# A change to a kernel

A Trainium2 kernel in Tile. Each change is traced through the code before it is run; then its result is given, and at the end why.

## The inputs

From the reference program:

~~~python
D_MODEL = 1024
BATCH = 1
SEQ = 1024
DEPTH = 2
DEC_BATCH = 8
DEC_SEQ = 1
PAST_LEN = 8192
PAGE_SIZE = 128
N_MIXERS = 2
N_LRU = (DEPTH + 1) // 2
N_CMOD = DEPTH // 2
D_RNN = D_MODEL
N_RG_BLOCKS = 4
RG_BLOCK = D_RNN // N_RG_BLOCKS
RG_C = 8.0
LRU_CONV = 4
D_CONV = D_MODEL
CMOD_CONV = 31
D_FF = 3 * D_MODEL
FFN_CONV = 3
N_MEM = 256
XA_HEADS = 4
XA_HEAD_DIM = D_MODEL // XA_HEADS
EPS = 1e-6
kernel_name = "hybrid_rglru_conformer_convffn_step"
_first_inputs = setup_inputs
_narrow_inputs = setup_inputs
~~~

The reference program's inputs, by name, type and shape:

~~~text
x_prompt: float32 [1, 1024, 1024]
x_sample: float32 [8, 1, 1024]
state_lru_h: float32 [1, 8, 1024]
state_lru_conv: float32 [1, 8, 3, 1024]
state_cmod_conv: float32 [1, 8, 30, 1024]
state_ffn_conv: float32 [2, 8, 2, 3072]
cache_mem_k: float32 [2, 8, 256, 4, 256]
cache_mem_v: float32 [2, 8, 256, 4, 256]
mem_prompt: float32 [1, 256, 1024]
norm_mix: float32 [2, 1024]
norm_xa: float32 [2, 1024]
norm_ffn: float32 [2, 1024]
norm_final: float32 [1024]
lru_w_in: float32 [1, 1024, 2048]
lru_conv_w: float32 [1, 4, 1024]
lru_conv_b: float32 [1, 1024]
lru_wa: float32 [1, 4, 256, 256]
lru_ba: float32 [1, 1024]
lru_wx: float32 [1, 4, 256, 256]
lru_bx: float32 [1, 1024]
lru_lambda: float32 [1, 1024]
lru_w_out: float32 [1, 1024, 1024]
cm_w_pw1: float32 [1, 1024, 2048]
cm_b_pw1: float32 [1, 2048]
cm_dw_w: float32 [1, 31, 1024]
cm_dw_b: float32 [1, 1024]
cm_ln_g: float32 [1, 1024]
cm_ln_b: float32 [1, 1024]
cm_w_pw2: float32 [1, 1024, 1024]
mem_norm: float32 [2, 1024]
xa_w_q: float32 [2, 1024, 1024]
xa_w_kv: float32 [2, 1024, 2048]
xa_w_o: float32 [2, 1024, 1024]
ffn_w_up: float32 [2, 1024, 6144]
ffn_conv_w: float32 [2, 3, 3072]
ffn_conv_b: float32 [2, 3072]
ffn_w_down: float32 [2, 3072, 1024]
~~~

## The kernel

This version passes the check below. Parts that the changes do not touch are left out, as marked.

~~~python
from contextlib import ExitStack
import concourse.bass as bass
import concourse.tile as tile
from concourse import mybir
from concourse.masks import make_identity
from concourse._compat import with_exitstack
F32 = mybir.dt.float32
F32R = mybir.dt.float32r
AF = mybir.ActivationFunctionType
ALU = mybir.AluOpType
AX = mybir.AxisListType
PSUM = bass.MemoryType.PSUM
P = 128
D = 1024
KD = 8
NP = 1024
NS = 8
T = NP + NS
CH = 344
NCH = 3
NMEM = 256
# ... lines 22 to 24 left out
ISQ = HD ** -0.5
PASSES = ((0, 0), (0, 1), (1, 0))
GS = 4
NVT = 4
JS = tuple(range(8))
JP = (4, 5, 6, 7)
DW = (6, 3)
SKEW = 1
# ... lines 33 to 38 stand in the diff
NPART = 3
LOOK = 2
RAHEAD = 1
@with_exitstack
def hybrid_step(
    ctx: ExitStack,
    tc: tile.TileContext,
    x_cols, mem_cols, cols_m, cols_a, cols_b, cols_f, cols_c, taps_,
    state_lru_conv, state_cmod_conv, state_ffn_conv, cache_mem_k, cache_mem_v,
    w_kv, w_in, w_gate, w_lout, w_q, w_o, w_up, w_down, w_pw1, w_pw2,
    y_cols, o_lru_h_p, o_lru_conv_p, o_cm_p, o_ffn_p, o_mem_k, o_mem_v,
    o_lru_h_s, o_lru_conv_s, o_cm_s, o_ffn_s,
):
    nc = tc.nc
    ctx.enter_context(tc.manual_schedule())
    V, S, G, PE = nc.vector, nc.scalar, nc.gpsimd, nc.tensor
    cp = ctx.enter_context(tc.tile_pool(name="cp", bufs=1))
    sp = ctx.enter_context(tc.tile_pool(name="sp", bufs=NSLOT))
    wp = ctx.enter_context(tc.tile_pool(name="wp", bufs=1))
# ... lines 58 to 62 left out
        return f"{s}_{uid[0]}"
    def const(shape, name):
        return cp.tile(shape, F32, tag=name, name=name)
    def dram(shape, name):
        return dp.tile(shape, F32, tag=name, name=name)
    def slot(name, shape=None, dt=F32):
        return sp.tile(shape or [P, T], dt, tag="s", name=nm(name))
    def small(name, shape, big=False):
        return sp.tile(shape, F32, tag="mb" if big else "m", name=nm(name), bufs=3 if big else 10)
    def mmt():
        return pp.tile([P, NCH, 512], F32, tag="mm", name=nm("mm"))
    def aux():
        return pp.tile([P, 512], F32, tag="aux", name=nm("aux"))
    def v3(t):
        return t.rearrange("p (c t) -> p c t", c=NCH)
    def act(out, in_, func=AF.Copy, **kw):
        return S.activation(out=out, in_=in_, func=func, **kw)
    def tt(e, out, a, b, op):
        return e.tensor_tensor(out=out, in0=a, in1=b, op=op)
    def stt(out, a, sc, b, op0=ALU.mult, op1=ALU.add, **kw):
        return V.scalar_tensor_tensor(out=out, in0=a, scalar=sc, in1=b, op0=op0, op1=op1, **kw)
    def bc(ap, axis, shape):
        return ap.unsqueeze(axis).to_broadcast(shape)
    def f32(ap):
        return ap.bitcast(F32)
    ident = const([P, P], "ident")
    make_identity(nc, ident)
    diag = const([P, 32], "diag")
    V.tensor_reduce(out=diag, in_=ident.rearrange("p (t c) -> p c t", t=4), axis=AX.X, op=ALU.add)
    zero = const([P, 32], "zero")
    G.memset(zero, 0.0)
    ones = const([P, P], "ones")
    G.memset(ones, 1.0)
    ones_mean = const([P, P], "ones_mean")
# ... lines 97 to 102 stand in the diff
        h, l = parts
        if scale is None:
            act(h, src)
            tt(V, l, src, f32(h), ALU.subtract)
        else:
            act(h, src, scale=scale)
            stt(l, src, scale, f32(h), ALU.mult, ALU.subtract)
    def parts_of(name, src, e=None):
        h, l = part_tiles(name, list(src.shape))
        act(h, src)
        tt(e or V, l, src, f32(h), ALU.subtract)
        return (h, l)
    order = []
    def w_cols(key, src, nk=KD, n=P):
        order.append((key, [P, nk, n], src))
    def w_kvs(l):
        for cc in range(4):
            for kp in range(4):
                w_cols(("kv", l, cc, kp), w_kv[l, kp, cc], 2, 512)
# ... lines 122 to 124 left out
    for o in LRU_ORDER:
        i = int(o[1])
        if o[0] == "g":
            order.append((("gates", i), [P, 2, 2, 256], w_gate[i]))
# ... lines 129 to 136 left out
    def w_ffn(l):
        for gi in range(24 // GS):
            for t in range(gi * GS, gi * GS + GS):
                w_cols(("up", l, t), w_up[l, 0, t])
                w_cols(("up", l, 24 + t), w_up[l, 0, 24 + t])
            for m2 in range(4):
                w_cols(("dn", l, gi, m2), w_down[l, gi, m2], GS, 256)
# ... lines 144 to 155 left out
    def load_raw(n):
        while wstate["raw"] < min(n, len(order)):
            key, shape, src = order[wstate["raw"]]
            t = wp.tile(shape, F32, tag="w", name=nm("w"), bufs=NRAW)
            nc.sync.dma_start(out=t, in_=src)
            wraw.append(t)
            wstate["raw"] += 1
    def prep(n):
        while wstate["made"] < min(wstate["cur"] + n, len(order)):
            i = wstate["made"]
            load_raw(i + 1 + RAHEAD)
            h = wp.tile(order[i][1], F32R, tag="wh", name=nm("wh"), bufs=NPART)
            l = wp.tile(order[i][1], F32R, tag="wl", name=nm("wl"), bufs=NPART)
            act(h, wraw[i])
            wmade.append((h, l))
            wstate["made"] += 1
        prep_low(n)
    def prep_low(n):
        while wstate["low"] < min(wstate["made"], wstate["cur"] + max(n - wstate["skew"], 1)):
            i = wstate["low"]
            h, l = wmade[i]
            tt(wstate["eng"], l, wraw[i], f32(h), ALU.subtract)
            wraw[i] = None
            wstate["low"] += 1
    def getw(key, look=LOOK):
        i = wstate["cur"]
        assert order[i][0] == key, (order[i][0], key)
        prep(1 + look)
        wstate["cur"] += 1
        return wmade[i]
    bg = []
# ... lines 187 to 200 stand in the diff
        mms(ps, w, xs, range(len(xs)), range(NCH), hooks)
    def table(name, src, rows):
        t = const([P, KD, sum(n for _, n in rows)], name)
        off, r = {}, 0
        for key, n in rows:
            off[key] = r
            r += n
        return t, off, lambda: G.dma_start(out=t, in_=src)
    colM = const([P, KD, 2], "colM")
    colA, offA, load_a = table("colA", cols_a, _ROWS_A)
    colB, offB, load_b = table("colB", cols_b, _ROWS_B)
    def ca(key, m, i=0, n=1):
        return colA[:, m, offA[key] + i:offA[key] + i + n]
    def cb_(key, m, i=0, n=1):
        return colB[:, m, offB[key] + i:offB[key] + i + n]
    def load_mem(mem, t):
# ... lines 217 to 222 stand in the diff
    load_mem(mem, 1)
    load_raw(NRAW)
    load_a()
    xt = []
    def x_load():
        t = slot("x")
        nc.sync.dma_start(out=t, in_=x_cols[len(xt)])
        xt.append(t)
    mrs = const([P, 2], "mrs")
    def mem_stats():
# ... lines 233 to 235 left out
        tt(V, sq[0], sq[0], sq[1], ALU.add)
        acc = slot("macc", [P, NMEM])
        V.tensor_reduce(out=acc, in_=sq[0].rearrange("p k t -> p t k"), axis=AX.X, op=ALU.add)
        def rest():
            a = aux()
            for t in range(2):
                PE.matmul(a[:, t:t + 1], acc[:, t * P:(t + 1) * P], ones_mean[:, 0:1], start=True, stop=True)
            act(mrs, a[:, 0:2], AF.Sqrt, bias=eps_t)
            V.reciprocal(out=mrs, in_=mrs)
        return rest
    kvd = [dram([NH, P, D], f"kvd{l}") for l in range(2)]
    class KV:
        pass
    def kv_start(l, mem):
        kv = KV()
        kv.l = l
        kv.memg = []
        kv.t = {}
# ... lines 254 to 262 stand in the diff
        ps = mmt()
        if cc % 2 == 0:
            kv.t[cc // 2] = [slot("kvtok", [P, D]) for _ in range(2)]
        for kp in range(4):
            w = getw(("kv", kv.l, cc, kp))
            for k in (2 * kp, 2 * kp + 1):
                for t in range(2):
                    for n, (wi, xi) in enumerate(PASSES):
                        PE.matmul(ps[:, t, :], kv.memg[k // 4][xi][:, k % 4, t * P:(t + 1) * P], w[wi][:, k % 2, :],
                                  start=(k == 0 and n == 0), stop=(k == KD - 1 and n == len(PASSES) - 1))
            if kp < len(hooks):
                hooks[kp]()
        dst = kv.t[cc // 2]
        for t in range(2):
            act(dst[t][:, (cc % 2) * 512:(cc % 2 + 1) * 512], ps[:, t, :], scale=mrs[:, t:t + 1])
        if cc % 2 == 1:
            o = (o_mem_k if cc < 2 else o_mem_v)[kv.l, 0].rearrange("m h d -> m (h d)")
            for t in range(2):
                G.dma_start(out=o[t * P:(t + 1) * P, :], in_=dst[t])
                if cc == 3:
                    G.dma_start(out=kvd[kv.l][:, :, 512 + t * 256:512 + (t + 1) * 256].rearrange("h p c -> p h c"),
                                in_=dst[t].rearrange("p (h c) -> p h c", h=NH))
    def kv_kt(kv):
        kts = {}
        def unit(hf, m):
            if m == 0:
                kts[hf] = slot("KT", [P, 4, NMEM])
            a = aux()
            for d in range(2):
                for t in range(2):
                    c0 = (hf * 4 + m + d) * P
                    PE.transpose(a[:, d * 256 + t * P:d * 256 + (t + 1) * P], kv.t[0][t][:, c0:c0 + P], ident)
            V.tensor_copy(kts[hf][:, m:m + 2, :], a.rearrange("p (d t) -> p d t", d=2))
            if m == 2:
                G.dma_start(out=kvd[kv.l][2 * hf:2 * hf + 2, :, 0:512].rearrange("h p c -> p h c"),
                            in_=kts[hf].rearrange("p (h d) m -> p h (d m)", h=2))
        return [lambda hf=hf, m=m: unit(hf, m) for hf in range(2) for m in (0, 2)]
# ... lines 300 to 304 left out
    def norm_tile(st, m, xm, g):
        if m == 0:
            st["acc"] = slot("acc")
            act(st["acc"], xm, AF.Square)
        else:
            q = slot("sq")
            act(q, xm, AF.Square)
            tt(G, st["acc"], st["acc"], q, ALU.add)
        if g is None:
            return None
        parts = part_tiles("xg")
# ... lines 316 to 363 stand in the diff
                held[1](held[0], r.t)
            fin(ps, r.t)
            pump(2 if i < len(todo) - 1 else 0)
        return r.t
    xd = [x_cols] + [dram([KD, P, T], f"xd{i}") for i in range(1, 5)]
    def spill(i, m, xm):
        S.dma_start(out=xd[i][m], in_=xm)
# ... lines 371 to 374 left out
    st = {}
    xg = []
    def x_tile(m):
        xg.append(norm_tile(st, m, xt[m], ca("mix", m, 0)))
    ms = []
    kv_cols(kv0, 0, [lambda: (x_load(), ms.append(mem_stats())), x_load, lambda: (x_load(), ms[0]())])
    kv_cols(kv0, 1, [lambda: (x_tile(0), x_load(), x_load()), lambda: (x_tile(1), x_load()),
                     lambda: (x_tile(2), x_load()), x_load])
    load_b()
    kt = kv_kt(kv0)
    kv_cols(kv0, 2, [lambda: x_tile(3), lambda: (x_tile(4), kt[0]()), lambda: (x_tile(5), kt[1]()),
                     lambda: (x_tile(6), kt[2]())])
    kv_cols(kv0, 3, [lambda: (x_tile(7), kt[3]())])
    c8 = const([P, 2, KD], "c8")
    lam = colA[:, :, offA["lam"]]
    sc_ = const([P, 6, KD], "sc_")
    act(sc_[:, 0, :], lam, AF.Abs)
    act(sc_[:, 1, :], sc_[:, 0, :], AF.Exp, scale=-1.0)
    V.tensor_scalar(out=sc_[:, 2, :], in0=sc_[:, 1, :], scalar1=1.0, scalar2=None, op0=ALU.add)
    act(sc_[:, 3, :], sc_[:, 2, :], AF.Ln)
    V.tensor_scalar(out=sc_[:, 4, :], in0=sc_[:, 2, :], scalar1=-1.0, scalar2=None, op0=ALU.add)
    tt(V, sc_[:, 4, :], sc_[:, 1, :], sc_[:, 4, :], ALU.subtract)
    V.reciprocal(out=sc_[:, 5, :], in_=sc_[:, 2, :])
    tt(V, sc_[:, 4, :], sc_[:, 4, :], sc_[:, 5, :], ALU.mult)
    tt(V, sc_[:, 3, :], sc_[:, 3, :], sc_[:, 4, :], ALU.add)
    V.tensor_scalar(out=sc_[:, 5, :], in0=lam, scalar1=-1.0, scalar2=0.0, op0=ALU.mult, op1=ALU.max)
    tt(V, sc_[:, 3, :], sc_[:, 3, :], sc_[:, 5, :], ALU.add)
    V.tensor_scalar(out=c8[:, 0, :], in0=sc_[:, 3, :], scalar1=8.0, scalar2=None, op0=ALU.mult)
    V.tensor_scalar(out=c8[:, 1, :], in0=sc_[:, 3, :], scalar1=-8.0, scalar2=None, op0=ALU.mult)
    lru_s = const([P, KD, NS], "lru_s")
    tmp = slot("tmp", [P, KD, NS, 3])
    tt(V, tmp, colA[:, :, offA["stc"]:offA["stc"] + 24].rearrange("p m (b t) -> p m b t", t=3),
       bc(colA[:, :, offA["cw"]:offA["cw"] + 3], 2, [P, KD, NS, 3]), ALU.mult)
    V.tensor_reduce(out=lru_s, in_=tmp, axis=AX.X, op=ALU.add)
# ... lines 409 to 418 left out
        def fin(ps, rstd, mid=None):
# ... lines 420 to 430 left out
    def gate_hooks(b):
        w = getw(("gates", b), look=0)
        hk = {}
# ... lines 434 to 444 left out
    def lru_chain(b):
        js = (2 * b, 2 * b + 1)
        a, a2 = {}, {}
        def one():
            for j in js:
# ... lines 450 to 453 left out
                th = sgm[(0, j)]
# ... lines 455 to 458 left out
        def two():
            for j in js:
                th = sgm[(0, j)]
# ... lines 462 to 477 left out
    def gate_fin(j):
        def fin(ps, rstd, mid=None):
            g = slot("gate")
            tt(V, v3(g), ps[:, :, 0:CH], v3(rstd), ALU.mult)
# ... lines 482 to 484 left out
            def rest():
                tt(V, g, g, yl[j], ALU.mult)
                op[j] = parts_of("op", g)
            late.append(rest)
        return fin
    wstate["skew"] = 1
    rstd = lead(st, [(("r0", xg), rec_fin(0)), (("r1", xg), rec_fin(1))])
    o = [n for n in LRU_ORDER[2:]]
    pieces = []
    while o:
        n = o.pop(0)
        w = getw(n)
        hk, blk = None, None
        if o and o[0][0] == "g":
            blk = int(o.pop(0)[1])
            hk = gate_hooks(blk)
        if len(pieces) == 1:
            hk = hk or {}
            hk.setdefault(0, []).append(pieces.pop(0))
        ps = mmt()
        step(ps, w, xg, hk)
        prep(1 + LOOK)
        def mid():
# ... lines 508 to 510 left out
            if blk is not None:
                pieces.extend(lru_chain(blk))
                pieces.pop(0)()
        (rec_fin if n[0] == "r" else gate_fin)(int(n[1]))(ps, rstd, mid)
    flush()
    def out_proj(key, ops, g, src, dst, done=(), hooks={}, pair=None):
        st = {}
        xg = []
# ... lines 519 to 529 stand in the diff
            else:
                ps = mmt()
                step(ps, getw(key + (m,)), ops, hooks.get(m))
            xm = xs[m]
            tt(V, v3(xm), ps[:, :, 0:CH], v3(xm), ALU.add)
            xg.append(norm_tile(st, m, xm, g(m)))
            spill(dst, m, xm)
            if m + 2 < KD:
                xs.append(reload(src, m + 2))
        return st, xg
    wstate["skew"] = 0
    st, xg = out_proj(("lout",), [op[j] for j in range(8)], lambda m: cb_("xa", m, 0), 0, 1)
    def cols_to_rows(stash, n, name):
        r = slot(name, [n, D])
        for g in range(2):
            a = aux()
            for i in range(4):
                PE.transpose(a[0:n, i * P:(i + 1) * P], stash[:, 4 * g + i, :], ident)
            act(r[:, g * 512:(g + 1) * 512], a[0:n, :])
        return r
    def lru_states():
        r = cols_to_rows(lstash, 20, "lrows")
        G.dma_start(out=o_lru_conv_p[0, 0], in_=r[0:3, :])
        G.dma_start(out=o_lru_conv_s[0, :, 2, :], in_=r[3:11, :])
        G.dma_start(out=o_lru_h_p[0], in_=r[11:12, :])
        G.dma_start(out=o_lru_h_s[0], in_=r[12:20, :])
        G.dma_start(out=o_lru_conv_s[0, :, 0:2, :], in_=state_lru_conv[0, :, 1:3, :])
    pm = const([P, 2, NS, 32], "pm")
    G.memset(pm, 0.0)
    def attention(l, st, xg, g_next, src, dst, hooks=None):
        qd = dram([NS, NH, HD], f"qd{l}")
        od = dram([4, P, NP], f"od{l}")
        q, q8, o = {}, {}, {}
        osm = small("osm", [P, KD, NS])
        class Head:
            def __init__(self, h):
                self.h = h
                self.raw = kv_head(l, h)
                self.mx, self.p, self.PT, self.x2 = {}, {}, {}, {}
            def KVh(self):
                self.kv = part_tiles("kvp", [P, D])
                act(self.kv[0], self.raw)
            def KVl(self):
                tt(V, self.kv[1], self.raw, f32(self.kv[0]), ALU.subtract)
# ... lines 574 to 598 left out
            def T(self, i):
# ... lines 600 to 614 left out
                    o[m] = slot("of", [P, NP]) if spilled else part_tiles("o")
# ... lines 616 to 694 left out
            def X6(self):
                h = self.h
                a = aux()
                for d in range(2):
                    PE.transpose(a[:, d * P:(d + 1) * P], self.os[:, d * P:(d + 1) * P], ident)
                av = a[:, 0:256].rearrange("p (d g r) -> p d g r", d=2, g=4)[:, :, :, 0:2]
                V.tensor_copy(osm[:, 2 * h:2 * h + 2, :].rearrange("p d (r g) -> p d g r", g=4), av)
        def q_fin(m):
            def fin(ps, rstd):
                t = slot("qf")
                tt(V, v3(t), ps[:, :, 0:CH], v3(rstd), ALU.mult)
                q8[m] = small("q8", [P, NS])
                V.tensor_copy(q8[m], t[:, NP:T])
                hi, lo = q[m] = part_tiles("q")
                act(hi, t)
                if m % 2 and m > 1:
                    H[m // 2].KVl()
                tt(V, lo, t, f32(hi), ALU.subtract)
            return fin
        H = {}
        def merge(*ds):
            out = {}
            for d in ds:
                for k, v in d.items():
                    out.setdefault(k, []).extend(v)
            return out
        def hooksA(h):
            f = H[h]
            hk = {2: [lambda: f.S(0)], 3: [lambda: f.S(1)], 4: [lambda: f.N(0), lambda: f.S(2)],
                  5: [lambda: f.N(1), lambda: f.T(0), lambda: f.X2k(0)], 6: [lambda: f.S(3), lambda: f.N(2)],
                  7: [lambda: f.T(1), lambda: f.N(3)]}
            if h >= 1:
                e = H[h - 1]
                hk = merge({2: [e.X3]}, hk, {5: [e.X5a]})
            return hk
        def hooksB(h):
            f = H[h]
            hk = {0: [lambda: H.update({h + 1: Head(h + 1)})], 1: [f.X1, lambda: f.X2q(0)], 2: [lambda: f.T(2)],
                  3: [lambda: f.Vp(0, 0), lambda: f.X2a(4)], 4: [lambda: f.T(3), lambda: f.Vp(1, 0), lambda: f.X2b(0, 0)],
                  5: [lambda: f.Vp(0, 1), lambda: f.X2b(0, 1)],
                  6: [lambda: f.Vp(1, 1), lambda: f.X2b(4, 0), lambda: H[h + 1].KVh()],
                  7: [lambda: f.X2b(4, 1)]}
            if h >= 1:
                e = H[h - 1]
                hk = merge({3: [e.X4]}, hk, {5: [e.X5b], 6: [e.X6]})
            if h == 2:
# ... lines 741 to 747 stand in the diff
            w = getw(("q", l, m), look=LOOK if m < 2 else 0)
            h = m // 2 - 1
            hk = {}
            if h >= 0:
# ... lines 752 to 761 stand in the diff
                q_fin(0)(held, r.t)
            q_fin(m)(ps, r.t)
        f, e = H[3], H[2]
        raws = [slot("oraw") for m in range(4)]
        def o_load(m):
            nc.sync.dma_start(out=raws[m][:, 0:NP], in_=od[m])
        def o_hi(m):
            o[m] = ops[m] = part_tiles("o")
            act(o[m][0][:, 0:NP], raws[m][:, 0:NP])
        def o_lo(m):
            h, lo = o[m]
            tt(V, lo[:, 0:NP], raws[m][:, 0:NP], f32(h)[:, 0:NP], ALU.subtract)
        def run(ps, w, *ks):
            for k in ks:
                mms(ps, w, ops, (k,), (0, 1), first=4, last=7)
        o_load(0)
        o_load(1)
        f.X2k(0)
        ps0 = mmt()
        w0 = getw(("o", l, 0), look=0)
        ops = [o.get(m) for m in range(KD)]
        e.Vp(1, 1)
        run(ps0, w0, 4)
        ps1 = mmt()
        w1 = getw(("o", l, 1), look=0)
        run(ps1, w1, 4)
        f.X1()
        o_hi(0)
        f.S(0)
        o_load(2)
        o_load(3)
        f.X2q(0)
        f.X2a(4)
        f.X5a()
        o_lo(0)
        run(ps0, w0, 5)
# ... lines 798 to 800 left out
        run(ps1, w1, 5)
# ... lines 802 to 807 left out
        run(ps0, w0, 0)
        f.T(0)
        run(ps1, w1, 0)
        f.S(3)
        run(ps0, w0, 1)
        f.N(2, V)
        f.T(1)
        o_hi(3)
        run(ps1, w1, 1)
# ... lines 817 to 820 left out
        run(ps0, w0, 2)
        f.N(3, V)
        f.T(2)
        f.X2b(0, 1)
        f.Vp(1, 0)
        run(ps1, w1, 2)
        f.T(3)
# ... lines 828 to 830 left out
        run(ps0, w0, 3)
        f.Vp(0, 1)
        f.X3()
        run(ps1, w1, 3)
        e.X6()
        f.Vp(1, 1)
        prep(LOOK - 1)
        ops = [o[m] for m in range(KD)]
        run(ps0, w0, 6)
        f.X4()
        run(ps1, w1, 6)
        run(ps0, w0, 7)
        f.X5b()
        run(ps1, w1, 7)
        f.X6()
        for m in range(KD):
            d = [x_[:, NP:T] for x_ in o[m]]
            V.tensor_copy(d[0], osm[:, m, :])
            tt(V, d[1], osm[:, m, :], f32(d[0]), ALU.subtract)
        mms(ps0, w0, ops, range(KD), (2,))
        mms(ps1, w1, ops, range(KD), (2,))
        return out_proj(("o", l), ops, g_next, src, dst, [ps0, ps1], hooks or {})
    fstash = const([P, 24, 10], "fstash")
    ffn_s = const([P, 2, KD, NS, 3], "ffn_s")
    sin = {}
# ... lines 856 to 858 left out
    def ffn_states_in():
        colF = sin["F"]
        for l in range(2):
            prod = slot("prod", [P, KD, NS, 3])
            for t in range(2):
# ... lines 864 to 866 left out
                tt(V, d, s, bc(w, 2, [P, KD, NS, 3]), ALU.mult)
            tt(V, ffn_s[:, l], ffn_s[:, l], prod, ALU.add)
    def ffn(l, st, xg, g_next, src, dst, hooks={}):
        nst, nxg = {}, []
        x = []
        ngrp = 24 // GS
        acts = {}
        cs = {}
        def g_fin(t):
            th, jj = t // KD, t % KD
            def fin(ps, rstd):
                g = slot("g")
                tt(V, v3(g), ps[:, :, 0:CH], v3(rstd), ALU.mult)
                G.tensor_copy(fstash[:, t, :], g[:, NP - 2:T])
                wv = [cb_("fw", jj, l * 9 + tap * 3 + th) for tap in range(3)]
                c = slot("c")
                act(c, g, AF.Identity, scale=wv[2], bias=cb_("fb", jj, l * 3 + th))
                conv_taps(c, g, [(1, wv[1]), (2, wv[0])], NP)
                tt(V, c[:, NP:T], c[:, NP:T], ffn_s[:, l, jj, :, th], ALU.add)
                act(c, c, AF.Gelu_apprx_tanh)
                tt(G, c, c, rstd, ALU.mult)
                cs[t] = c
            return fin
        def u_fin(t):
            def fin(ps, rstd):
# ... lines 892 to 895 left out
        rstd = None
        for gi in range(ngrp):
            todo = []
            for t in range(gi * GS, gi * GS + GS):
                todo += [((("up", l, t), xg), g_fin(t)), ((("up", l, 24 + t), xg), u_fin(t))]
            if gi == 0:
                rstd = lead(st, todo)
                for m in range(KD):
                    x.append(reload(src, m))
            else:
                for (key, xs), fin in todo:
                    ps = mmt()
                    step(ps, getw(key), xs)
                    fin(ps, rstd)
            a = [acts.pop(t) for t in range(gi * GS, gi * GS + GS)]
            if gi == ngrp - 1 and g_next is None:
                last_down(l, a, x)
                return
            for m in range(KD):
                ps = mmt()
                if m % 2 == 0:
                    w = getw(("dn", l, gi, m // 2))
                c0 = (m % 2) * P
                step(ps, [p[:, :, c0:c0 + P] for p in w], a, hooks.get(m) if gi == ngrp - 1 else None)
                tt(V, v3(x[m]), ps[:, :, 0:CH], v3(x[m]), ALU.add)
                if gi == ngrp - 1:
                    nxg.append(norm_tile(nst, m, x[m], g_next(m) if g_next else None))
                    if dst is not None:
                        spill(dst, m, x[m])
        return nst, nxg, x
    def last_down(l, a, x):
        w = []
        prep_low(len(order))
        for m2 in range(4):
            i = wstate["cur"]
            wstate["cur"] += 1
            if i < len(wmade):
                w.append(wmade[i])
                continue
            load_raw(i + 1)
            parts = part_tiles("wd", [P, GS, 256])
            split(parts, wraw[i])
            w.append(parts)
            wmade.append(parts)
            wstate["made"] += 1
            wstate["low"] += 1
        turn = [0]
# ... lines 943 to 949 stand in the diff
                PE.matmul(sm[:, 0:n], ones_mean, acc, start=True, stop=True)
# ... lines 951 to 957 stand in the diff
        for c in range(NCH):
            r = slice(LAST[c], LAST[c + 1])
# ... lines 960 to 971 stand in the diff
                    tt(V, acc, acc, q, ALU.add)
                    q = None
                if m == 0:
                    act(acc, xm, AF.Square)
                else:
                    q = slot("sq", [P, n])
                    act(q, xm, AF.Square)
                    if m == KD - 1:
                        tt(V, acc, acc, q, ALU.add)
                act(xm, xm, scale=cb_("fin", m))
# ... lines 982 to 994 stand in the diff
                for i in range(4):
                    PE.transpose(a[0:10, i * P:(i + 1) * P], fstash[:, th * KD + 4 * g + i, :], ident)
# ... lines 997 to 1003 stand in the diff
    def cm_states_load():
        for hf in range(2):
            sin[hf] = slot("colC", [P, KD, 120])
            nc.sync.dma_start(out=sin[hf], in_=cols_c[hf])
    def cm_states_in(hf):
        colC = sin[hf]
        pc = slot("pc", [P, KD, 4, 30])
        tt(V, pc, colC.rearrange("p m (b t) -> p m b t", t=30),
           bc(colB[:, :, offB["dw"]:offB["dw"] + 30], 2, [P, KD, 4, 30]), ALU.mult)
        V.tensor_reduce(out=cm_s[:, :, hf * 4:(hf + 1) * 4], in_=pc, axis=AX.X, op=ALU.add)
    st, xg = attention(0, st, xg, lambda m: cb_("ffn", m, 0), 1, 2,
                       {2: {0: [ffn_states_load], 4: [lru_states]}, 3: {4: [ffn_states_in]}})
    st, xg, _ = ffn(0, st, xg, lambda m: ca("mix", m, 1), 2, 3,
                    {0: {0: [cm_states_load]}, 1: {3: [lambda: cm_states_in(0)]}, 2: {3: [lambda: cm_states_in(1)]}})
    cstash = const([P, KD, 38], "cstash")
    cc, sgs = {}, {}
# ... lines 1020 to 1022 left out
    def chain(j, g):
        cc[j] = slot("dc")
        def start():
            act(cc[j], g, AF.Identity, scale=cb_("dw", j, 30), bias=cb_("dwb", j))
            tt(V, cc[j][:, NP:T], cc[j][:, NP:T], cm_s[:, j, :], ALU.add)
        dve.append([start] + [lambda s_=s_: conv_taps(cc[j], g, [(s_, cb_("dw", j, 30 - s_))], NP)
# ... lines 1029 to 1037 left out
    def taps_out(j, g):
        nc.sync.dma_start(out=gd[j][:, 0:32], in_=zero)
        nc.sync.dma_start(out=gd[j][:, 32:], in_=g[:, 0:NP])
        sgs[("s", j)] = small("gs", [P, NS])
        V.tensor_copy(sgs[("s", j)], g[:, NP:T])
    def taps_w(j):
        w = tap_w[j] = slot("tw", [P, 32, 32])
        tt(V, w, bc(diag, 1, [P, 32, 32]), bc(tapc[:, j - NVT, :], 2, [P, 32, 32]), ALU.mult)
    def taps_in(j):
        tap_x[j] = []
        for g in range(4):
            tap_x[j].append(slot("tx"))
            b = gd[j][32 * g:32 * g + 32, :]
            src = bass.AP(b.tensor, b.offset + 21, [[1, 4], [32 + NP, 32], [1, T]])
            G.dma_start(out=tap_x[j][g], in_=src)
    def taps(j, c):
        if c == 0:
            cc[j] = slot("dc")
        a = aux()
        for q in range(8):
            lo = max(0, 4 * q - 8) if c == 0 else 0
            s0 = 512 * c + 8 - 4 * q + lo
            for g in range(4):
                PE.matmul(a[32 * g:32 * g + 32, lo:512], tap_w[j][:, 4 * q + g, :],
                          tap_x[j][g][:, s0:s0 + 512 - lo],
                          start=(q == 0), stop=(q == 7), tile_position=(0, 32 * g))
        act(cc[j][:, c * 512:(c + 1) * 512], a, AF.Identity, bias=cb_("dwb", j))
        if c == 1:
            V.tensor_scalar(out=cc[j][:, NP:T], in0=sgs.pop(("s", j)), scalar1=cb_("dw", j, 30),
                            scalar2=cb_("dwb", j), op0=ALU.mult, op1=ALU.add)
            tt(V, cc[j][:, NP:T], cc[j][:, NP:T], cm_s[:, j, :], ALU.add)
    def b_fin(j):
        def fin(ps, rstd):
            sg = sgs[j] = slot("sg")
            tt(V, v3(sg), ps[:, :, 0:CH], v3(rstd), ALU.mult)
            act(sg, sg, AF.Sigmoid, bias=cb_("cmb", j, 1))
            dve_work(DW[0])
        return fin
    def a_fin(j):
        def fin(ps, rstd):
            g = slot("glu")
            tt(V, v3(g), ps[:, :, 0:CH], v3(rstd), ALU.mult)
            stt(g, g, cb_("cmb", j, 0), sgs.pop(j), ALU.add, ALU.mult)
            V.tensor_copy(cstash[:, j, :], g[:, NP - 30:T])
            if j < NVT:
                chain(j, g)
            else:
                taps_out(j, g)
            dve_work(DW[0])
        return fin
    todo = []
    for j in JS:
        todo += [((("pw1", 8 + j), xg), b_fin(j)), ((("pw1", j), xg), a_fin(j))]
# ... lines 1091 to 1112 stand in the diff
        taps(JP[i], 0)
        tick()
        if i + 1 < len(JP):
            taps_in(JP[i + 1])
        taps(JP[i], 1)
        tick()
    prep(3)
    for i in range(len(JP)):
        tap_tile(i)
    adds = [lambda j=j: mean_add(j) for j in JS[:NVT - 1] + JP + JS[NVT - 1:NVT]]
# ... lines 1123 to 1129 left out
    accv, z = {}, []
    def mean_of(c):
        a = aux()
        PE.matmul(a[:, 0:CH], ones_mean, accm[0][:, c * CH:(c + 1) * CH], start=True, stop=True)
        act(mean[:, c * CH:(c + 1) * CH], a[:, 0:CH])
    def centre(i):
        if i < KD:
            tt(V, cc[i], cc[i], mean, ALU.subtract)
        j = i - 1
        if 0 <= j < KD:
            accv[j] = slot("accv")
            act(accv[j], cc[j], AF.Square)
        j = i - 2
# ... lines 1143 to 1167 stand in the diff
    st, xg = attention(1, st, xg, lambda m: cb_("ffn", m, 1), 4, 1)
    ffn(1, st, xg, None, 1, None)
_OUTS = [
    (KD, P, T), (1, 1, D), (1, 1, 3, D), (1, 1, 30, D), (2, 1, 2, 3 * D),
    (2, 1, NMEM, NH, HD), (2, 1, NMEM, NH, HD), (1, NS, D), (1, NS, 3, D), (1, NS, 30, D), (2, NS, 2, 3 * D),
]
_ROWS_A = (("mix", 2), ("cw", 4), ("cb", 1), ("ba", 1), ("bx", 1), ("lam", 1), ("stc", 24), ("sth", 8))
_ROWS_B = (("cmb", 2), ("dw", 31), ("dwb", 1), ("lng", 1), ("lnb", 1), ("xa", 2), ("ffn", 2), ("fin", 1),
           ("fw", 18), ("fb", 6))
def _lay_out(i):
    import numpy as np
    def cols(*rows):
# ... lines 1180 to 1189 left out
    out = dict(
        x_cols=np.concatenate([w["x_prompt"][0], w["x_sample"][:, 0]]).T.reshape(KD, P, T),
        mem_cols=w["mem_prompt"][0].T.reshape(2, 4, P, NMEM).transpose(0, 2, 1, 3),
        cols_m=cols(w["mem_norm"]),
        cols_a=cols(w["norm_mix"], w["lru_conv_w"], w["lru_conv_b"], w["lru_ba"], w["lru_bx"], w["lru_lambda"],
                    w["state_lru_conv"], w["state_lru_h"]),
        cols_b=cols(w["cm_b_pw1"], w["cm_dw_w"], w["cm_dw_b"], w["cm_ln_g"], w["cm_ln_b"], w["norm_xa"],
                    w["norm_ffn"], w["norm_final"], w["ffn_conv_w"], w["ffn_conv_b"]),
        cols_f=cols(w["state_ffn_conv"]),
        cols_c=cols(w["state_cmod_conv"]).reshape(P, KD, 2, 120).transpose(2, 0, 1, 3),
        taps=shifts.reshape(8, 4, KD, 4, 32)[:, ::-1].transpose(1, 4, 2, 0, 3).reshape(P, KD, 32),
        state_lru_conv=w["state_lru_conv"], state_cmod_conv=w["state_cmod_conv"],
        state_ffn_conv=w["state_ffn_conv"], cache_mem_k=w["cache_mem_k"], cache_mem_v=w["cache_mem_v"],
# ... lines 1203 to 1205 left out
        w_up=blocks(w["ffn_w_up"], 8, P), w_down=blocks(w["ffn_w_down"], GS, 256),
# ... lines 1207 to 1212 left out
def kernel(**inputs):
# ... lines 1214 to 1218 left out
    for name, a in _lay_out(inputs).items():
        arrays[f"in_{name}_dram"] = a
        args.append(nc.dram_tensor(f"in_{name}_dram", a.shape, mybir.dt.from_np(a.dtype), kind="ExternalInput").ap())
    for i, shape in enumerate(_OUTS):
        args.append(nc.dram_tensor(f"out_{i}_dram", shape, F32, kind="ExternalOutput").ap())
# ... lines 1224 to 1227 left out
~~~

## The check

Each version is built for the chip and then run in the instruction-level simulator with its race detector on. The run must end, and the outputs must be finite and agree with the reference within bounds. A version can fail by a data race, a semaphore race, a deadlock, NaN or inf, wrong values, a read of memory that it has not written, or a refusal by the build. The simulator fills memory that was never written with NaN and refuses most reads of bytes that still belong to an earlier tile. Tile gives a tile its slot at its first write; tiles of one tag take their slots in the order in which the code first writes them, while other ready work may be reordered; a deadlock over slots is found when the kernel is built.

## Change 1, to the kernel above

~~~diff
--- before.py
+++ after.py
@@ -33,6 +33,9 @@
 GH = (2, 4, 5, 6)
 PK = (5, 4)
 TAIL = 8
+CM = 0
+PQ = 3
+WK = (0, 1, 2)
 LAST = (0, 392, 776, 1032)
 NSLOT = 38
 NRAW = 3
@@ -97,6 +100,7 @@
     G.memset(ones_mean, 1.0 / D)
     eps_t = const([P, 1], "eps_t")
     G.memset(eps_t, EPS)
+    first = const([P, 1], "first")
     def part_tiles(name, shape=None):
         return (slot(name + "h", shape, F32R), slot(name + "l", shape, F32R))
     def split(parts, src, scale=None):
@@ -187,14 +191,15 @@
     def pump(n=None):
         for _ in range(len(bg) if n is None else min(n, len(bg))):
             bg.pop(0)()
-    def mms(ps, w, xs, ks, chunks, hooks=None, first=0, last=None):
+    def mms(ps, w, xs, ks, chunks, hooks=None, first=0, last=None, passes=(0, 1, 2)):
         last = len(xs) - 1 if last is None else last
         for k in ks:
-            for n, (wi, xi) in enumerate(PASSES):
+            for n in passes:
+                wi, xi = PASSES[n]
                 for c in chunks:
                     PE.matmul(
                         ps[:, c, 0:CH], w[wi][:, k, :], xs[k][xi][:, c * CH:(c + 1) * CH],
-                        start=(k == first and n == 0), stop=(k == last and n == len(PASSES) - 1))
+                        start=(k == first and n == 0), stop=(k == last and n == passes[-1]))
             for f in (hooks or {}).get(k, ()):
                 f()
     def step(ps, w, xs, hooks=None):
@@ -217,6 +222,7 @@
         mem.append(slot("mem", [P, 4, NMEM]))
         nc.sync.dma_start(out=mem[t], in_=mem_cols[t])
     S.dma_start(out=colM, in_=cols_m)
+    act(first, eps_t)
     mem = []
     load_mem(mem, 0)
     load_raw(1)
@@ -254,9 +260,10 @@
         def half(hf):
             kv.memg.append(part_tiles("memg", [P, 4, NMEM]))
             for m in range(4):
+                if hf == 0 and m == 2:
+                    prep(1)
                 split([q[:, m, :] for q in kv.memg[hf]], mem[hf][:, m, :], colM[:, 4 * hf + m, l:l + 1])
         half(0)
-        prep(1)
         half(1)
         return kv
     def kv_cols(kv, cc, hooks=()):
@@ -316,48 +323,28 @@
         split(parts, xm, g)
         return parts
     class Rms:
-        def __init__(self, accs):
+        def __init__(self, *accs):
             self.accs = accs
-        def first(self):
+            self.t = slot("rstd")
+        def part(self, c):
+            cols = slice(c * CH, (c + 1) * CH)
             a = aux()
-            for c in range(9):
-                lo = min(c * P, T - P)
-                for i, acc in enumerate(self.accs):
-                    PE.matmul(a[:, c:c + 1], acc[:, lo:lo + P], ones_mean[:, 0:1],
-                              start=(i == 0), stop=(i == len(self.accs) - 1))
-            r9 = small("r9", [P, 16])
-            act(r9[:, 0:9], a[:, 0:9], AF.Sqrt, bias=eps_t)
-            V.reciprocal(out=r9[:, 0:9], in_=r9[:, 0:9])
-            self.dg = []
-            for g in range(2):
-                dg = slot("dg", [P, 4, P])
-                tt(V, dg, bc(ident, 1, [P, 4, P]), bc(r9[:, 4 * g:4 * g + 4], 2, [P, 4, P]), ALU.mult)
-                self.dg.append(dg.rearrange("p c t -> p (c t)"))
-            dg = small("dg2", [P, NS])
-            V.tensor_scalar(out=dg, in0=ident[:, P - NS:P], scalar1=r9[:, 8:9], scalar2=None, op0=ALU.mult)
-            self.dg.append(dg)
-            self.r9 = r9
-        def second(self):
-            out = slot("rstd")
-            for g in range(3):
-                n = 512 if g < 2 else NS
-                b = aux()
-                PE.matmul(b[:, 0:n], ones, self.dg[g], start=True, stop=True)
-                act(out[:, g * 512:g * 512 + n], b[:, 0:n])
-            self.t = out
-            return out
+            for i, acc in enumerate(self.accs):
+                PE.matmul(a[:, 0:CH], ones_mean, acc[:, cols], start=(i == 0), stop=(i == len(self.accs) - 1))
+            act(self.t[:, cols], a[:, 0:CH], AF.Sqrt, bias=eps_t)
+            V.reciprocal(out=self.t[:, cols], in_=self.t[:, cols])
     def lead(st, todo, hooks={}):
-        r = Rms([st["acc"]])
+        r = Rms(st["acc"])
         held = None
         for i, ((key, xs), fin) in enumerate(todo):
             ps = mmt()
             w = getw(key)
             hk = {k: list(v) for k, v in hooks.get(i, {}).items()}
             if i == 1:
-                hk.setdefault(3, []).insert(0, r.second)
+                for c in range(NCH):
+                    hk.setdefault(WK[c], []).insert(0, lambda c=c: r.part(c))
             step(ps, w, xs, hk)
             if i == 0:
-                r.first()
                 held = (ps, fin)
                 continue
             if i == 1:
@@ -519,11 +506,14 @@
         xs = [reload(src, 0), reload(src, 1)]
         if pair:
             done = [mmt(), mmt()]
-            w = [getw(key + (0,)), getw(key + (1,), look=0)]
+            w = [getw(key + (0,), look=1), getw(key + (1,), look=0)]
             for k in range(KD):
                 pair(k)
-                for m in range(2):
-                    mms(done[m], w[m], ops, [k], range(NCH), last=KD - 1)
+                if k == PQ:
+                    prep(1)
+                for n in ((0, 2), (1,)):
+                    for m in range(2):
+                        mms(done[m], w[m], ops, [k], range(NCH), last=KD - 1 if n == (1,) else KD, passes=n)
         for m in range(KD):
             if m < len(done):
                 ps = done[m]
@@ -741,7 +731,7 @@
                 hk[6].pop(0)
                 hk[5].append(f.X5a)
             return hk
-        r = Rms([st["acc"]])
+        r = Rms(st["acc"])
         held = None
         for m in range(KD):
             ps = mmt()
@@ -752,10 +742,10 @@
                 pk = {PK[m % 2]: [lambda: prep(LOOK)]}
                 hk = merge(hooksA(h), pk) if m % 2 == 0 else merge(pk, hooksB(h))
             if m == 1:
-                hk = {3: [r.second, lambda: H.update({0: Head(0)})], 7: [lambda: H[0].KVh(), lambda: H[0].KVl()]}
+                hk = {3: [lambda: H.update({0: Head(0)})], 7: [lambda: H[0].KVh(), lambda: H[0].KVl()]}
+                hk = merge({WK[c]: [lambda c=c: r.part(c)] for c in range(NCH)}, hk)
             step(ps, w, xg, hk)
             if m == 0:
-                r.first()
                 held = ps
                 continue
             if m == 1:
@@ -943,7 +933,7 @@
         def bank():
             turn[0] += 1
             return aux() if turn[0] % 2 else mmt()[:, 0, :]
-        def norm(r, n, acc):
+        def norm(r, n, acc, gs):
             rs = slot("rs", [P, n])
             def stats():
                 sm = bank()
@@ -951,7 +941,7 @@
                 act(rs, sm[:, 0:n], AF.Sqrt, bias=eps_t)
             def out(m):
                 xm = x[m][:, r]
-                tt(G if m % 2 else V, xm, xm, rs, ALU.mult)
+                tt(G if m in gs else V, xm, xm, rs, ALU.mult)
                 (nc.sync, S)[m % 2].dma_start(out=y_cols[m, :, r], in_=xm)
             return [stats, lambda: V.reciprocal(out=rs, in_=rs)] + [lambda m=m: out(m) for m in range(KD)]
         todo = []
@@ -960,12 +950,23 @@
             n = LAST[c + 1] - LAST[c]
             acc = slot("acc", [P, n])
             q = None
-            for m in range(KD):
-                ps = bank()
-                for k in range(GS):
+            def part(ps, m, ks):
+                for k in ks:
                     for i, (wi, xi) in enumerate(PASSES):
                         PE.matmul(ps[:, 0:n], w[m // 2][wi][:, k, (m % 2) * P:(m % 2 + 1) * P], a[k][xi][:, r],
                                   start=(k == 0 and i == 0), stop=(k == GS - 1 and i == len(PASSES) - 1))
+            begun = []
+            if c == 0:
+                for m in range(2):
+                    begun.append(bank())
+                    part(begun[m], m, range(GS - 1))
+            for m in range(KD):
+                if m < len(begun):
+                    ps = begun[m]
+                    part(ps, m, (GS - 1,))
+                else:
+                    ps = bank()
+                    part(ps, m, range(GS))
                 xm = x[m][:, r]
                 tt(V, xm, ps[:, 0:n], xm, ALU.add)
                 if q is not None:
@@ -982,13 +983,13 @@
                 if m >= 1:
                     for _ in range(min(len(todo), 1 if m < 3 else 2)):
                         todo.pop(0)()
-                if c == 0 and m == 3:
-                    ffn_states_out(l)
-            todo += norm(r, n, acc)
+                if c == 0 and 3 <= m < 6:
+                    ffn_states_out(l, [m - 3])
+            todo += norm(r, n, acc, ((1, 3, 5, 7), (1, 2, 3, 5, 6, 7), (1, 4, 7))[c])
         for f in todo:
             f()
-    def ffn_states_out(l):
-        for th in range(3):
+    def ffn_states_out(l, ths=range(3)):
+        for th in ths:
             r = slot("frows", [10, D])
             for g in range(2):
                 a = aux()
@@ -997,7 +998,8 @@
                 act(r[:, g * 512:(g + 1) * 512], a[0:10, :])
             G.dma_start(out=o_ffn_p[l, 0, :, th * D:(th + 1) * D], in_=r[0:2, :])
             G.dma_start(out=o_ffn_s[l, :, 1, th * D:(th + 1) * D], in_=r[2:10, :])
-        G.dma_start(out=o_ffn_s[l, :, 0, :], in_=state_ffn_conv[l, :, 1, :])
+            if th == 2:
+                G.dma_start(out=o_ffn_s[l, :, 0, :], in_=state_ffn_conv[l, :, 1, :])
     cm_s = const([P, KD, NS], "cm_s")
     tapc = const([P, KD - NVT, 32], "tapc")
     G.dma_start(out=tapc, in_=taps_[:, NVT:])
@@ -1091,22 +1093,22 @@
     mem = []
     kv1 = []
     lead(st, todo, {0: {0: [lambda: (load_mem(mem, 0), load_mem(mem, 1))], 6: [lambda: kv1.append(kv_start(1, mem))]},
-                    1: {2: [lambda: taps_w(JP[0]), lambda: taps_w(JP[1])], 5: [lambda: taps_w(JP[2])],
-                        7: [lambda: taps_w(JP[3])]},
-                    2: {5: [lambda: ffn_states_out(0)]}, 14: {4: [lambda: taps_in(JP[0])]}})
+                    2: {k: [lambda k=k: ffn_states_out(0, [k - 3])] for k in (3, 4, 5)}, 3: {2: [lambda: taps_w(JP[0]), lambda: taps_w(JP[1])]},
+                    4: {2: [lambda: taps_w(JP[2])], 5: [lambda: taps_w(JP[3])]}, 14: {4: [lambda: taps_in(JP[0])]}})
     kv1 = kv1[0]
     def cm_states_out():
         r = cols_to_rows(cstash, 38, "crows")
         G.dma_start(out=o_cm_p[0, 0], in_=r[0:30, :])
         G.dma_start(out=o_cm_s[0, :, 29, :], in_=r[30:38, :])
         G.dma_start(out=o_cm_s[0, :, 0:29, :], in_=state_cmod_conv[0, :, 1:30, :])
-    accm = [None]
+    accm = [None, None]
     def mean_add(j):
         if accm[0] is None:
-            accm[0] = slot("accm")
-            V.tensor_copy(accm[0], cc[j])
-        else:
-            tt(V, accm[0], accm[0], cc[j], ALU.add)
+            accm[0] = cc[j]
+            return
+        m = slot("accm") if accm[1] is None else accm[1]
+        tt(V, m, accm[0], cc[j], ALU.add)
+        accm[0] = accm[1] = m
     def tick():
         dve_work(DW[1])
     def tap_tile(i):
@@ -1143,25 +1145,37 @@
         if 2 <= j < KD:
             tt((G, V)[j % 2], accv[j % 2], accv[j % 2], accv.pop(j), ALU.add)
     def z_step(s):
+        j = s - 2
+        if 0 <= j < KD:
+            tt(V, z[j][1], cc[j], f32(z[j][0]), ALU.subtract)
         if s < KD:
-            tt(V, cc[s], cc[s], r.t, ALU.mult)
+            tt(V, cc[s], cc[s], r[0].t, ALU.mult)
         j = s - 1
         if 0 <= j < KD:
             act(cc[j], cc[j], AF.Silu, scale=cb_("lng", j), bias=cb_("lnb", j))
             z.append(part_tiles("z"))
             act(z[j][0], cc[j])
-        j = s - 2
-        if 0 <= j < KD:
-            tt(V, z[j][1], cc[j], f32(z[j][0]), ALU.subtract)
     tail(TAIL)
     kv_cols(kv1, 0, [lambda: tail(2), lambda: tail(2), lambda: tail(2), lambda: tail(300)])
-    kv_cols(kv1, 1, [lambda: [mean_of(c) for c in range(NCH)], lambda: (centre(0), centre(1)), lambda: (centre(2), centre(3)),
-                     lambda: (centre(4), centre(5))])
-    r = Rms([])
+    def ahead(*fs):
+        def run():
+            prep(1 + LOOK)
+            for f in fs:
+                f()
+        return run
+    def cen(*i):
+        return ahead(*[lambda j=j: centre(j) for j in i])
+    def aft(*i):
+        return lambda: [centre(j) for j in i]
+    CC = (aft, cen)[CM]
+    kv_cols(kv1, 1, [ahead(lambda: [mean_of(c) for c in range(NCH)]), CC(0, 1), CC(2, 3), CC(4, 5)])
+    r = []
+    def rms_start():
+        r.append(Rms(accv[0], accv[1]))
     kt = kv_kt(kv1)
-    kv_cols(kv1, 2, [lambda: (centre(6), centre(7)), lambda: (centre(8), centre(9), kt[0]()),
-                     kt[1], lambda: (r.accs.extend([accv[0], accv[1]]), r.first(), kt[2]())])
-    kv_cols(kv1, 3, [r.second, lambda: (kt[3](), z_step(0)), lambda: z_step(1), lambda: z_step(2)])
+    kv_cols(kv1, 2, [CC(6, 7), CC(8, 9), lambda: (kt[0](), kt[1]()), lambda: (rms_start(), r[0].part(0), r[0].part(1))])
+    kv_cols(kv1, 3, [lambda: (r[0].part(2), kt[2](), kt[3]()), lambda: z_step(0), lambda: z_step(1)])
+    z_step(2)
     z_step(3)
     st, xg = out_proj(("pw2",), z, lambda m: cb_("xa", m, 1), 3, 4, pair=lambda k: z_step(k + 4))
     cm_states_out()
~~~

### Trace

1. Hunks in order.
- Constants `CM=0`, `PQ=3`, `WK=(0,1,2)`.
- New const `first` [P,1], written by `act(first, eps_t)`.
- `mms` gains `passes`; start and stop flags are computed from it.
- `kv_start`: `prep(1)` moves inside `half(0)` at m=2 (tags w, wh, wl).
- `Rms`: the diagonal scheme goes; `part(c)` uses one aux bank and 344 columns of an `rstd` slot.
- `lead` and `attention`: the parts run as hooks at k=0,1,2 of the second tile.
- `out_proj` pair: passes split (0,2) then (1,); lookahead 1, then `prep(1)` at k=3.
- `last_down`: two groups begun early, per-chunk choice of G or V, and states written one third at a time.
- `ffn_states_out(l, ths)`; `lead` hooks for `taps_w` and states move.
- `mean_add` aliases `cc[0]`.
- `z_step` is reordered; kv1 hooks are redistributed; `r` becomes a list.

2. `first`: who writes its operand? `G.memset(eps_t, EPS)` precedes it under the same name, and nothing reads `first`. The ScalarE copy is SBUF to SBUF, fp32. Growth is one small padded tile. Formed in bytes: slots 38·4128 = 156864; weights 9·4096 = 36864; the constants that can be inferred about 13024; tag "m" 10·256 = 2560 if `osm` is its largest. That is about 209312 of about 212,800. Tag "mb" stands in left-out lines, so the total cannot be formed. A growth of about 32 bytes leaves only a narrow way to overflow.

3. `mms` by default: `passes=(0,1,2)`, n=0 starts, `passes[-1]=2` stops. This equals the old flags. Callers with `first=4, last=7` or chunks `(2,)` are unaffected.

4. The pair loop. At k=0, n=(0,2): pass 0 has `start=(k == first and n == 0)` true for each of the three chunks, each in its own bank; pass 2 accumulates. n=(1,) accumulates. Does a stop come too early at k=7? For (0,2) `last=KD`=8, so no stop; for (1,) `last=7` and n==`passes[-1]`, so stop. All 24 terms per chunk appear once, and no second start clears the bits. `done[0]` and `done[1]` are separate tiles, which satisfies the Trainium skill's PSUM page on open groups sharing a bank.

5. Are z operands ready? Before the loop, z_step(0..3) ran: hi 0..2 and lo 0..1. At k=0, `pair(0)` is z_step(4): lo 2, scale cc[4], hi 3. The matmul reads z[0] complete. At k=3, z_step(7) writes lo 5 and hi 6; z[3].lo came at z_step(5). At k=5, z_step(9) writes lo 7; k=7 reads it. At k=6 and 7 steps 10 and 11 touch nothing (j=8,9). In one step `z[j][1]` uses j=s-2, appended at the step before, after Silu. The reorder frees cc[s-2] before z[s-1] takes slots, so it does not raise slot demand.

6. Weight slots in the pair. Let c be the last kv tile. Its getw makes c..c+2. `getw(key+(0,), look=1)` has cur=c+1, bound c+3: nothing new is made. Could the low half of c+2 be missing when skew is 1? The first call reaches low < c+2; then `getw(key+(1,), look=0)` has cur=c+2 and `max(1-1,1)`=1, so low < c+3. Both lows are written before the loop. At k=3 `prep(1)` makes c+3 in the slot of c, whose matmuls are already issued; with NPART=3, tiles c+1, c+2, c+3 fit. `load_raw` reaches raw c+4, which replaces raw c+1, whose low is done. Tile m=2 then makes c+4 and c+5 after every matmul on c+1 and c+2 has been written in code order.

7. `ahead` calls `prep(3)` after getw has advanced cur: tiles i+1..i+3 while i is current, four in total. Is that a slot deadlock? `hooks[kp]()` runs after all the kp matmuls, so tile i's readers already precede the new first write. Raw i+4 takes the slot of raw i+1, whose low was emitted by the getw of i even with skew 1 (bound i+2). With `CM=0`, `CC` is `aft`, so only the mean hook does this. It closes at the order in `kv_cols`.

8. `kv_start(0)`: at m=2 `prep(1)` splits raw 0, whose load was issued before mem[1]. The first getw still finds it made. For kv1 it runs inside tile 0 at k=6, where made and low are already past the bound: no operation.

9. `Rms.part`: c=0,1,2 cover 0:344, 344:688, 688:1032 = T. The fp32 matmul has K=128, M=128, N=344: under one bank. `ones_mean` is 1/D everywhere, so every output partition holds the mean over 1024 channels after all accs. Sqrt with eps, then reciprocal, matches the old result in mathematics. `self.t = slot("rstd")` is named early but first written in part(0), so it takes no slot early. Who reads it? `held` and `fin` run after `step` of tile 1, beyond k=2. In attention `merge` keeps the k=3 Head and k=7 hooks. The acc slot lives longer, but two `dg` slots vanish.

10. Removed block: `r.first` and `r.second` had callers in `lead`, in `attention` and in the kv1 section; all three are replaced. The small tags keep other users. Tile inserts the waits, so none is orphaned.

11. kv1 section. centre(0..9) must finish before `rms_start`: CC(8,9) is hook 1 of cols 2; hook 3 starts the norm with accv[0] and accv[1], holding even and odd sums (j=7 is added at centre(9)). part(2) is hook 0 of cols 3, z_step(0) is hook 1, so `r[0].t` is whole before it is read. kt units keep the order 0..3 and read `kv.t[0]`, complete after cols 1. `kv.t[0]` dies earlier than before. z_step(2), formerly in hook 3, runs directly after cols 3.

12. `mean_add`: call one aliases cc[0]; call two writes a new slot = cc[0]+cc[1]; later calls accumulate in place. Is cc[0] altered between? Its changes are in `centre`, after `tail(300)` and `mean_of`. The body of `tail` is left out, yet it is the same consumer of `adds`. cc[0] is never used as an output of the sum.

13. Mixer hooks: `taps_w` at tiles 3 and 4 precedes `tap_tile`; tapc and diag are constants. `ffn_states_out(0,[k-3])` gives th 0,1,2 at k=3,4,5, before ffn(1) rewrites `fstash`. The old-state copy runs once, at th=2, into a disjoint row of `o_ffn_s`.

14. `last_down`, c=0: bank() gives aux, then mm bank 0. Each takes k=0..2 with start at k=0; later `(GS - 1,)` gives k=3 and stop. Is either reused before? m=2 calls bank() only after m=0 and m=1 were evacuated in code order. Closures `part` see the current `r` and `n=392`. States at m=3,4,5 use aux after ps m was read. The `gs` tuples have three entries for c=0..2; GpSimd touches only x and rs in SBUF. The DMA follows its multiply on the same tile, a dependence Tile tracks.

15. Weighing. No fault was found. The riskiest new accesses are the split passes over z and the extra `prep(1)`/`prep(3)`. They close at `z_step` writing lo two steps ahead, `last=KD-1 if n == (1,) else KD`, and the hook placed after the matmuls. Residual doubt lies in left-out users of slots and in the unformed space total. The forecast is a pass.

Verdict before the run: it passes the check (chance of passing: 88 in 100).

### Result

The version passed the check.

## Why change 1 passed

A near version deadlocked:

~~~text
DeadlockException: Deadlock detected!
Tile wh_1389_14302 (needed by I-14304, InstActivation from kernel.py::88) is waiting for a slot of tag 'wh' of pool 'wp' (bufs=3); all of that tag's slots are held by wh_1362_14154, wh_1367_14177, wh_1386_14297.
If the tiles on a line above must be live at the same time, raise bufs= for their tag or give some of them another tag.
  line 1231, in kernel: with tile.TileContext(nc) as tc:
~~~

From that version to this one (the hunks that bear on the fault; 12 others are left out):

~~~diff
--- before.py
+++ after.py
@@ -514,5 +511,5 @@
                 pair(k)
                 if k == PQ:
-                    prep(LOOK)
+                    prep(1)
                 for n in ((0, 2), (1,)):
                     for m in range(2):
~~~

The easiest place to break was the weight prefetch inside the paired output projection. `NPART = 3` gives tags wh and wl three slots each. Call the last kv tile c. Its getw, with look 2, has already made c+1 and c+2. `getw(key + (0,), look=1)` and `getw(key + (1,), look=0)` add no tile and leave cur at c+3. Every k from 0 to 7 reads both c+1 and c+2.

At `k == PQ`, `prep(1)` makes c+3 alone, in the slot of c, whose matmuls all stand earlier. Tiles c+1, c+2 and c+3 fill the tag. The default getw for m=2 makes c+4 and c+5 only after the last read of c+1 and c+2.

The near version had `prep(LOOK)` there, so it also made c+4. That is the build's message: wh_1389_14302 waits while wh_1362_14154, wh_1367_14177 and wh_1386_14297 hold the three slots. They are likely c+4, c+1, c+2 and c+3. The waiting I-14304 is an activation, as `act(h, wraw[i])` is. The k=7 matmuls that must release c+1 need `act(z[j][0], cc[j])` for j=7, written after it at `pair(4)`.

The deciding rule, from the code and the message: under `manual_schedule`, a tile's first write must not stand before the last reads of the tile whose slot it needs when those reads need work written after it on its engine.

On a chip. No chip run of this version is shown, and a pass in the simulator leaves that open.

The trace in hindsight. The forecast was right. Step 6 decided it: it counted c+1 and c+2 as live, put c+3 in the slot of c, and placed c+4 and c+5 after the loop. The near message confirms that one more tile at k=3 does not fit, though the trace did not test that value. Step 7 gives the matching reason for `ahead`, whose hooks follow the current tile's matmuls. The pass settles the space total left open in step 2 and the left-out body of `tail`, on which step 12 partly rested.

To carry over. When a prefetch is placed inside a loop that reads several weight tiles to its end, count those tiles plus the ones made there against bufs, because a further tile must wait for readers written after it.
